# A change to a kernel

A Trainium2 kernel in raw Bass. Each change is traced through the code before it is run; then its result is given, and at the end why.

## The inputs

From the reference program:

~~~python
D_MODEL = 1024
BATCH = 1
SEQ = 1024
DEPTH = 2
CHUNK = 64
N_A = DEPTH // 2
N_B = DEPTH - N_A
HEAD_DIM = 64
H_A = D_MODEL // HEAD_DIM
D_ATT = H_A * HEAD_DIM
Q_BLOCK = 128
H_B = D_MODEL // HEAD_DIM
KV_B = 4
GROUP_B = H_B // KV_B
WINDOW = 128
N_WIN_CHUNKS = WINDOW // CHUNK
D_FF = 2816
CONV_W = 3
EPS = 1e-6
NEG = -1e30
kernel_name = "yoco_fox_swa_sink_convffn_adaln"
_drawn_inputs = setup_inputs
def setup_inputs(seed: int = 0) -> dict:
    key = jax.random.key(seed)
    ks = jax.random.split(key, 24)
    D = D_MODEL
    nrm = jax.random.normal
    f32 = jnp.float32
    return {
        "x": nrm(ks[0], (BATCH, SEQ, D), f32),
        "c": nrm(ks[1], (BATCH, D), f32),
        "ada_w": nrm(ks[2], (DEPTH, D, 6 * D), f32) * (0.5 * D ** -0.5),
        "ada_b": nrm(ks[3], (DEPTH, 6 * D), f32) * 0.02,
        "norm1_g": 1.0 + 0.02 * nrm(ks[4], (DEPTH, D), f32),
        "norm2_g": 1.0 + 0.02 * nrm(ks[5], (DEPTH, D), f32),
        "a_w_in": nrm(ks[6], (N_A, D, 3 * D_ATT + H_A), f32) * D ** -0.5,
        "a_b_f": 2.0 + 0.5 * nrm(ks[7], (N_A, H_A), f32),
        "a_w_o": nrm(ks[8], (N_A, D_ATT, D), f32) * D_ATT ** -0.5,
        "kv_ada_w": nrm(ks[9], (D, 2 * D), f32) * (0.5 * D ** -0.5),
        "kv_ada_b": nrm(ks[10], (2 * D,), f32) * 0.02,
        "kv_norm_g": 1.0 + 0.02 * nrm(ks[11], (D,), f32),
        "kv_w": nrm(ks[12], (D, 2 * KV_B * HEAD_DIM), f32) * D ** -0.5,
        "b_w_q": nrm(ks[13], (N_B, D, H_B * HEAD_DIM), f32) * D ** -0.5,
        "b_sinks": nrm(ks[14], (N_B, H_B), f32),
        "b_w_o": nrm(ks[15], (N_B, H_B * HEAD_DIM, D), f32) * (H_B * HEAD_DIM) ** -0.5,
        "ffn_w_up": nrm(ks[16], (DEPTH, D, 2 * D_FF), f32) * D ** -0.5,
        "ffn_conv_w": nrm(ks[17], (DEPTH, CONV_W, 2 * D_FF), f32) * CONV_W ** -0.5,
        "ffn_conv_b": nrm(ks[18], (DEPTH, 2 * D_FF), f32) * 0.02,
        "ffn_w_down": nrm(ks[19], (DEPTH, D_FF, D), f32) * D_FF ** -0.5,
        "final_g": 1.0 + 0.02 * nrm(ks[20], (D,), f32),
    }
def setup_inputs(seed=0):
    import zlib
    import numpy as np
    out = dict(_drawn_inputs(seed))
    spreads = {}
    factors = {'norm1_g': 8.0,
     'norm2_g': 6.618,
     'kv_ada_b': 8.0,
     'kv_norm_g': 8.0,
     'b_sinks': 4.38,
     'ffn_conv_b': 7.198,
     'final_g': 2.937}
    for name, (base, spread) in spreads.items():
        noise = np.random.default_rng([zlib.crc32(name.encode()), seed]).standard_normal(out[name].shape)
        drawn = base * np.exp(spread * noise) if base else spread * noise
        out[name] = __import__('jax').numpy.asarray(drawn.astype(out[name].dtype))
    for name, factor in factors.items():
        out[name] = (out[name] * factor).astype(out[name].dtype)
    return out
~~~

## The kernel

This version passes the check below. Parts that the changes do not touch are left out, as marked.

~~~python
from contextlib import ExitStack
import numpy as np
import concourse.bass as bass
from concourse import mybir
F32 = mybir.dt.float32
F32R = mybir.dt.float32r
ALU = mybir.AluOpType
ACT = mybir.ActivationFunctionType
P = 128
D = 1024
S = 1024
HALF = 512
KT = D // P
# ... lines 14 to 16 left out
CH = 64
FF = 2816
FT = FF // P
NG = 4
EPS = 1e-6
NEG = -1e30
# ... lines 23 to 31 left out
RAW = 2
SPL = 3
M_SH1, M_SC1, M_G1, M_SH2, M_SC2, M_G2 = (8 * i for i in range(6))
M_L1 = 48
M_KV = 96
G_N1, G_N2, G_KV, G_FIN = 0, 16, 32, 40
# ... lines 38 to 52 stand in the diff
def task_span(t):
# ... lines 54 to 64 stand in the diff
    elif g < NG - 1:
        fill, done, first = FILL_2, 0, 8 * g + 8
    else:
# ... lines 68 to 74 left out
def program(nc, x_t, c_t, ada_w, kv_ada_w, mod_b, gains, w_stream, w_f, b_f, sinks, conv, ident, mask,
            stair, alibi, out_t):
    ctx = ExitStack()
    with ctx:
# ... lines 79 to 82 left out
        def sem(name):
            return ctx.enter_context(nc.semaphore(name))
        H = at("H", [P, KT, 2, S], F32R, 0)
        ada_raw0 = at("ada_raw0", [P, 4, KT, 512], F32, 0)
        X = at("X", [P, KT, S], F32, 64)
        w_raw = at("w_raw", [P, RAW, 1024], F32, 96)
        w_spl = at("w_spl", [P, SPL, 2, 1024], F32R, 104)
# ... lines 90 to 110 left out
        wf_raw = at("wf_raw", [P, KT, 16], F32, 204)
        tri = at("tri", [P, P], F32, 204.5)
        mask_f = at("mask_f", [P, P], F32, 205)
        ada_acc0 = at("ada_acc0", [P, 4, 512], F32, 160)
        nF16 = at("nF16", [16, S], F32, 200)
# ... lines 116 to 136 left out
        CB = 215.5
        id_f = at("id_f", [P, P], F32, CB + 0.0)
        id_r = at("id_r", [P, P], F32R, CB + 0.5)
# ... lines 140 to 142 left out
        modb = at("modb", [P, 112], F32, CB + 2.5)
        gain = at("gain", [P, 48], F32, CB + 3.0)
        coef = at("coef", [P, 48], F32, CB + 3.25)
        conv_s = at("conv_s", [P, 2, 2 * FT, 4], F32, CB + 3.5)
        bf_s = at("bf_s", [P, 16], F32, CB + 5.0)
        sink_s = at("sink_s", [P, 8], F32, CB + 5.125)
        c_s = at("c_s", [P, KT], F32, CB + 5.1875)
# ... lines 150 to 162 left out
        BK = [ctx.enter_context(nc.psum_tensor(f"bank{i}", [P, 4, HALF], F32)) for i in range(2)]
        def bank(i, lo=0, hi=HALF):
            return BK[i // 4][:, i % 4, lo:hi]
        def pair(i):
            return BK[i // 4][:, i % 4:i % 4 + 2, :].rearrange("p a b -> p (a b)")
# ... lines 168 to 170 left out
        dF = nc.dram_tensor("scratch_f", [16, S], F32).ap()
        raw_in = [sem(f"raw_in{i}") for i in range(RAW)]
        w_hi = sem("w_hi")
# ... lines 174 to 185 stand in the diff
        ada_ps = sem("ada_ps")
        ada_ev = sem("ada_ev")
# ... lines 188 to 196 left out
        z_v = sem("z_v")
        z_a = sem("z_a")
        f_ps = sem("f_ps")
# ... lines 200 to 204 left out
        qk_lo = sem("qk_lo")
        v_ps = sem("v_ps")
        v_hi = sem("v_hi")
        v_lo = sem("v_lo")
# ... lines 209 to 214 left out
        p_exp = sem("p_exp")
        p_hi = sem("p_hi")
        p_lo = sem("p_lo")
        pv_ps = sem("pv_ps")
# ... lines 219 to 260 left out
        N_ADA_A = 4 + 4 * NG
        ADA_STEPS_A, ADA_IN_A = 8 * 4 * NG, 32 * 4 * NG
# ... lines 263 to 266 left out
                (G_N1 + 8, M_L1 + M_SC1, M_L1 + M_SH1), (G_N2 + 8, M_L1 + M_SC2, M_L1 + M_SH2)]
        def q_bank(hp, hh):
            return 6 + hh if hp else hh
# ... lines 270 to 281 stand in the diff
                sp.dma_start(w_raw[:, u % RAW, :], w_stream[pos]).then_inc(raw_in[u % RAW], 16)
            load(0, 0, None)
            load(1, 1, None)
# ... lines 285 to 293 stand in the diff
                    load(it * 6 + u, u, it * 6 + u - 1)
            for pos in range(W_TILES // 6 * 6, W_TILES):
                load(pos, pos, pos - 1)
        @block.gpsimd
        def _(pool):
            def split(pos, u, raw_value, free):
                pool.wait_ge(raw_in[u % RAW], raw_value)
# ... lines 301 to 310 stand in the diff
                hi, lo = wvg[:, 4 * pos:4 * pos + 4, 0, 0:256], wvg[:, 4 * pos:4 * pos + 4, 1, 0:256]
                pool.tensor_scalar(hi, raw, 1.0, 1.0, ALU.mult, ALU.mult).then_inc(w_hi, 1)
                pool.wait_ge(w_hi, pos + 1)
                pool.tensor_tensor(lo, raw, hi.bitcast(F32), ALU.subtract).then_inc(w_ready, 1)
# ... lines 315 to 324 stand in the diff
                pool.memset(KL[b][64:96].bitcast(F32), 1.0).then_inc(rows_set, 1)
                pool.wait_ge(rows_set, 2 * b + 1)
# ... lines 327 to 332 left out
            split(5, 5, 16 * 3, 3)
# ... lines 334 to 339 left out
        def _(pe):
            def product(dst, stat, mov, ks=range(KT), release=0):
                for k in ks:
                    for a, b in ((0, 0), (0, 1), (1, 0)):
                        last = pe.matmul(dst, stat(k, a), mov(k, b), start=(k == 0 and a + b == 0),
                                         stop=(k == KT - 1 and a == 1))
                        if release:
                            last.then_inc(w_used, release)
                            release = 0
                return last
# ... lines 350 to 353 left out
            def ada_cols(acc, cols, need, slot_bank, col0, steps=ada_step):
                pe.wait_ge(steps, need)
                for j in range(cols):
                    last = pe.matmul(bank(slot_bank, col0 + j, col0 + j + 1), acc[:, j * P:j * P + P],
                                     one_s[:], start=True, stop=True)
                last.then_inc(ada_ps, 1)
            def over_partitions(src, first, last_one, release=0):
                for hh in range(2):
                    last = pe.matmul(bank(hh), ones[:], src[:, hh * HALF:hh * HALF + HALF], start=first, stop=last_one)
                    if hh == 0 and release:
                        last.then_inc(w_used, release)
                last.then_inc(sum_ps, 1)
            def square_sum(n, release=0):
                pe.wait_ge(ss_done, 7 * n)
                over_partitions(ss, True, False, release)
# ... lines 369 to 381 stand in the diff
                pe.wait_ge(h_lo, k + 1)
                for tt in range(8):
                    for a, b in ((0, 0), (0, 1), (1, 0)):
                        last = pe.matmul(bank(tt, 0, 272), H[:, k, a, tt * P:tt * P + P], wvg[:, k, b, :],
                                         start=(k == 0 and a + b == 0), stop=(k == KT - 1 and a == 1))
                        if k + tt + a + b == 0:
                            last.then_inc(w_used, 2)
# ... lines 389 to 396 stand in the diff
                        pe.wait_ge(v_lo, n + 1)
                    pe.wait_ge(w_ready, pos + 1)
                last = product(bank(4 + n if n < 4 else 6 + n % 2), w_tile(pos), h_cols(hh * HALF, HALF), [k],
# ... lines 400 to 408 stand in the diff
            for i in range(7):
                last = pe.matmul(bank(2, (i + 1) * 16, P), ones[:], lf[:, i, None, :].to_broadcast([P, 7 - i, 16]),
# ... lines 411 to 437 stand in the diff
                elif c == 1:
                    pe.wait_ge(ada_ev, ada_done)
                    if h:
                        pe.wait_ge(s_read, NM * h)
                else:
                    pe.wait_ge(s_read, NM * h + c - 1)
                i, half = MAXIMA[c]
                k0 = half * HALF
                n = min(HALF, (i + 1) * P - k0)
                diagonal = half == i // 4
                last = pe.matmul(bank(c % 2, 0, n), QS[pp][:, e, i * P:i * P + P], KS[pp][:, e, k0:k0 + n],
                                 start=True, stop=True)
                if diagonal:
                    last = pe.matmul(bank(c % 2, n - P, n), id_r[:], mask_r[:], start=False, stop=True,
                                     skip_group_check=True)
                last.then_inc(m_ps, 1)
            def turn_max(h):
                pe.wait_ge(nm_done, 3 * h + 3)
                pe.transpose(bank(0, 0, P)[0:16], nmx[h % 2][:], id_f[:]).then_inc(mt_ps, 1)
            def score(g, T):
                h, t = 4 * g + T // NT, T % NT
                pp, e, n_task = h // 2 % 2, h % 2, 4 * NT * g + T
                c, kb = TASKS[t]
                lo, n = task_span(t)
                if t == 0:
# ... lines 463 to 471 stand in the diff
                                  start=True, stop=False)
                if T == 0:
# ... lines 474 to 477 left out
                diagonal = kb >= 4 * c
                last = pe.matmul(bank(b, 0, n), KL[pp][:, e, kb * P:kb * P + P], QM[pp][:, e, lo:lo + n],
                                 start=False, stop=True)
                if diagonal:
                    last = pe.matmul(bank(b, 0, P), mask_r[:], id_r[:], start=False, stop=True,
                                     skip_group_check=True)
                last.then_inc(s_ps, 1)
            def value(g, T):
                h, t = 4 * g + T // NT, T % NT
                hl, n_task = T // NT, 4 * NT * g + T
                c, kb = TASKS[t]
# ... lines 489 to 494 stand in the diff
                e = hl % 2
                high = V[:, kb, hl // 2, e:e + 2, :].rearrange("p a b -> p (a b)")
                low = V[:, kb, hl // 2, 3 + e:5 + e, :].rearrange("p a b -> p (a b)")
                slot = n_task % 3
                pe.matmul(dst, high, PH[slot][:, 0:n], start=(kb == 0), stop=False, skip_group_check=True)
# ... lines 500 to 536 stand in the diff
                w0 = [W_OUT_A, W_OUT_B][layer]
                for m in range(8):
                    pe.wait_ge(w_ready, w0 + m + 1)
                    if m >= 2:
                        pe.wait_ge(wo_ev, 8 * layer + m - 1)
                    for k in range(KT):
                        if m == 0:
                            pe.wait_ge(o_lo, 8 * layer + k + 1)
                        for hh in range(2):
# ... lines 546 to 548 left out
            def ffn(layer):
                w0 = W_FFN[layer]
                u0 = 2 * FT * layer
                def first_pair():
                    pe.wait_ge(w_ready, w0 + 2)
# ... lines 554 to 559 left out
                def up_tile(slot, gv, pos, before, release=1):
                    pe.wait_ge(w_ready, pos + 1)
# ... lines 562 to 588 left out
                def body(it, ada, ada_before):
                    pos = it * 6 + (w0 - 2)
# ... lines 591 to 600 left out
                def body1():
                    pos = w0 + 4
# ... lines 603 to 712 left out
        def _(act):
# ... lines 714 to 724 left out
            def root(n):
                nc.scalar.preload_act_table_set("natural_log_exp_and_others")
                act.wait_ge(sum_ps, 8 + 2 * n)
                nc.scalar.activation(rstd[:], pair(0), ACT.Ln, bias=eps_s[:], scale=1.0 / D).then_inc(rt_done, 1)
                act.wait_ge(rt_done, n + 1)
                nc.scalar.activation(rstd[:], rstd[:], ACT.Exp, scale=-0.5).then_inc(rs_done, 1)
            def modulate(hn, used=None):
                sh = MODS[hn][2]
                for k in range(KT):
# ... lines 734 to 736 left out
                    a, b = coef[:, 8 * hn + k:8 * hn + k + 1], mods[:, sh + k:sh + k + 1]
                    nc.scalar.activation(hf[:, k % 2], tn[:, k % 2], ACT.Identity, scale=a, bias=b)
# ... lines 739 to 748 stand in the diff
            act.wait_ge(gate_in, 48)
            nc.scalar.activation(mask_r[:], mask_f[:], ACT.Copy)
            nc.scalar.activation(wvg[:, :, 0, 256:272], wf_raw[:], ACT.Copy).then_inc(const_r, 1)
# ... lines 752 to 754 left out
                              ).then_inc(nf_in[h % 2], 16)
            def load_ada(piece, half):
# ... lines 757 to 763 stand in the diff
                if is_k:
                    nc.scalar.activation(KS[pp][64:128, e, cols], rows, ACT.Copy)
                    nc.scalar.activation(KS[pp][0:64, e, cols], rows, ACT.Copy).then_inc(qk_hi, 1)
                else:
# ... lines 768 to 775 stand in the diff
                h, n_task = 4 * g + T // NT, 4 * NT * g + T
                c, kb = TASKS[T % NT]
                n = task_span(T % NT)[1]
                act.wait_ge(s_ps, n_task + 1)
                if n_task >= 3:
                    act.wait_ge(pv_ps, n_task - 2)
                nc.scalar.activation(PF[n_task % 3][:, 0:n], bank(4 + n_task % 2, 0, n), ACT.Exp,
                                     bias=negFT[:, kb, h:h + 1]).then_inc(p_exp, 1)
            def high_task(g, T):
                n_task = 4 * NT * g + T
                n = task_span(T % NT)[1]
                act.wait_ge(p_exp, n_task + 1)
                nc.scalar.activation(PH[n_task % 3][:, 0:n], PF[n_task % 3][:, 0:n], ACT.Copy).then_inc(p_hi, 1)
            def log_sums(chunk):
                h, c = chunk // 2, chunk % 2
                act.wait_ge(pv_ps, NT * h + 4 + 8 * c)
# ... lines 792 to 796 left out
            def inverse_sums(chunk):
# ... lines 798 to 818 left out
            def o_high(k):
                act.wait_ge(o_in[k % 4], 16 * (k // 4 + 1))
                nc.scalar.activation(H[:, k, 0], O_rawA[:, k % 4], ACT.Copy).then_inc(o_hi, 1)
            load_ada(0, 0)
            act.wait_ge(z_v, 2)
            v_high(0, 0)
            v_high(0, 1)
            act.wait_ge(z_v, 3)
            nc.scalar.activation(ze[:], za[:], ACT.Exp, scale=-1.0).then_inc(z_a, 1)
            act.wait_ge(z_a, 1)
# ... lines 829 to 865 stand in the diff
                        load_negf(4 * g + 2)
# ... lines 867 to 876 stand in the diff
                        load_o(T - 25)
                    if g == NG - 1 and T in (31, 33, 35, 37):
                        o_high((T - 31) // 2)
                    if g == NG - 1 and T in (34, 36, 38):
# ... lines 881 to 883 left out
                    if g == NG - 1 and T in (41, 43, 45):
                        o_high((T - 41) // 2 + 4)
# ... lines 886 to 892 stand in the diff
            inverse_sums(31)
            act.wait_ge(o_add, 32)
            nc.scalar.activation(H[:, 7, 0, HALF:S], O_st[:, HALF:S], ACT.Copy).then_inc(o_hi, 1)
            def out_proj():
# ... lines 897 to 900 left out
                for k in range(8):
                    act.wait_ge(o_in[k % 4], 16 * (O_IN_A[k % 4] + k // 4 + 1))
                    nc.scalar.activation(H[:, k, 0], O_raw[:, k % 4], ACT.Copy).then_inc(o_hi, 1)
# ... lines 904 to 912 left out
            def ffn(layer):
                u0, d0 = 2 * FT * layer, 88 * layer
                def tap(s, gv, tile, ut, low_need=None):
# ... lines 916 to 918 left out
                    dst = (cG if gv == 0 else cV)[:, s]
# ... lines 920 to 1003 left out
            for u in range(35):
# ... lines 1005 to 1019 left out
                if u >= 3:
                    v = u - 3
                    act.wait_ge(pvB_ps, v + 1)
                    for e in range(2):
                        if 2 * v + e >= 2:
                            act.wait_ge(o_addB, 2 * v + e - 1)
                        src = bank(4 + v % 2)[64 - 64 * e:128 - 64 * e].rearrange("p (n e q) -> p n e q", e=2, q=CH)
# ... lines 1027 to 1050 left out
        def _(dve):
# ... lines 1052 to 1065 left out
            def scaled(hn, k, free):
                if k >= 2:
                    dve.wait_ge(free, (8 * hn if hn < 5 else 0) + k - 1)
                V_.tensor_tensor(tn[:, k % 2], X[:, k], rstd[:], ALU.mult).then_inc(t_done, 1)
            def low(hn, k):
                dve.wait_ge(h_hi, 8 * hn + k + 1)
                V_.tensor_tensor(H[:, k, 1], hf[:, k % 2], H[:, k, 0].bitcast(F32), ALU.subtract).then_inc(h_lo, 1)
# ... lines 1073 to 1078 left out
            def ada_steps(acc, raw, first, ks=range(KT), steps=ada_step):
                for k in ks:
                    if k == 0:
                        V_.tensor_scalar(acc, raw(k), c_act[:, 0:1], None, ALU.mult).then_inc(steps, 1)
                    else:
                        dve.wait_ge(steps, first + k)
                        V_.scalar_tensor_tensor(acc, raw(k), c_act[:, k:k + 1], acc, ALU.mult,
                                                ALU.add).then_inc(steps, 1)
# ... lines 1087 to 1089 left out
            dve.wait_ge(cact_done, 1)
            def ada0_mods(j):
                dve.wait_ge(ada_ps, j + 1)
# ... lines 1093 to 1100 stand in the diff
            dve.wait_ge(ada_ev, 4)
            coefficients(0)
            dve.wait_ge(const_r, 1)
            V_.tensor_tensor(wvg[:, :, 1, 256:272], wf_raw[:], wvg[:, :, 0, 256:272].bitcast(F32),
                             ALU.subtract).then_inc(vg_in, 1)
            dve.wait_ge(rs_done, 1)
            modulate(0)
            V_.tensor_tensor(sel[0:16, :], id_f[0:16, 0:8], id_f[0:16, 8:16], ALU.add)
# ... lines 1109 to 1115 stand in the diff
            dve.wait_ge(v_ps, 8)
            for b in range(2):
                V_.tensor_tensor(zb[:, 4 * b:4 * b + 4, :], BK[b][:, :, 256:272],
                                 bf_s[:, None, :].to_broadcast([P, 4, 16]), ALU.add).then_inc(z_v, 1)
            dve.wait_ge(z_v, 2)
            V_.scalar_tensor_tensor(za[:], zb[:], -1.0, zb[:], ALU.mult, ALU.max).then_inc(z_v, 1)
            v_low(0, 0)
            v_low(0, 1)
            dve.wait_ge(z_v, 3)
            V_.tensor_scalar(zb[:], zb[:], 0.0, None, ALU.min).then_inc(z_v, 1)
            dve.wait_ge(z_v, 4)
            dve.wait_ge(z_a, 2)
            V_.tensor_tensor(lf[:], zb[:], zl[:], ALU.subtract).then_inc(z_v, 1)
# ... lines 1129 to 1135 stand in the diff
                if is_k:
                    V_.tensor_tensor(KL[pp][0:64, e, cols], rows, KS[pp][0:64, e, cols].bitcast(F32),
                                     ALU.subtract).then_inc(qk_lo, 1)
                else:
                    V_.scalar_tensor_tensor(QS[pp][64:128, e, cols], rows, QSCALE, QS[pp][0:64, e, cols].bitcast(F32),
                                            ALU.mult, ALU.subtract).then_inc(qk_lo, 1)
            def row_max(h, c):
                i, half = MAXIMA[c]
                k0 = half * HALF
                n = min(HALF, (i + 1) * P - k0)
                dve.wait_ge(m_ps, NM * h + c + 1)
                if c == 0:
                    dve.wait_ge(nf_in[h % 2], 16 * (h // 2 + 1))
                V_.tensor_tensor_reduce(bank(c % 2, 0, n), bank(c % 2, 0, n), negF[:, h % 2, k0:k0 + n], 1.0, NEG,
                                        ALU.add, ALU.max, mx[h % 2][:, i + 4 * half:i + 4 * half + 1]
                                        ).then_inc(s_read, 1)
            def negate_max(h):
# ... lines 1153 to 1156 left out
                V_.tensor_scalar(nm[:, 0:8].bitcast(F32R), m[:, 0:8], -1.0, None, ALU.mult).then_inc(nm_done, 1)
                dve.wait_ge(nm_done, 3 * h + 2)
                V_.scalar_tensor_tensor(nm[:, 8:16], m[:, 0:8], -1.0, nm[:, 0:8], ALU.mult,
                                        ALU.subtract).then_inc(nm_done, 1)
            def max_rows(h):
                dve.wait_ge(mt_ps, h + 1)
                V_.tensor_tensor(QM[h // 2 % 2][64:80, h % 2, :].rearrange("p (i q) -> p i q", i=8),
                                 bank(0, 0, P)[0:16][:, None, :].to_broadcast([16, 8, P]),
                                 sel[0:16, :, None].to_broadcast([16, 8, P]), ALU.mult).then_inc(m_rows, 1)
            def low_task(g, T):
                n_task = 4 * NT * g + T
                n = task_span(T % NT)[1]
                dve.wait_ge(p_hi, n_task + 1)
                V_.tensor_tensor(PL[n_task % 3][:, 0:n], PF[n_task % 3][:, 0:n], PH[n_task % 3][:, 0:n].bitcast(F32),
                                 ALU.subtract).then_inc(p_lo, 1)
            def normalize(chunk):
# ... lines 1173 to 1177 left out
                V_.tensor_tensor(O_st[64 * e:64 * e + 64, c * HALF:c * HALF + HALF], bank(2 + chunk % 2)[64 * e:64 * e + 64],
                                 rec[64 * c:64 * c + 64, :], ALU.mult).then_inc(o_add, 1)
# ... lines 1180 to 1183 left out
            def ada_one(piece, k):
                if k % 4 == 0:
                    dve.wait_ge(ada_in, 32 * piece + 16 * (k // 4 + 1))
                ada_steps(ada_acc_a[:], lambda k: ada_raw_a[:, k % 4, :], 8 * piece, ks=[k])
            def ada_mods(piece):
                dve.wait_ge(ada_ps, 4 + piece + 1)
                V_.tensor_tensor(mods[:, 16 + 2 * piece:18 + 2 * piece], bank(1, 0, 2),
                                 modb[:, 16 + 2 * piece:18 + 2 * piece], ALU.add).then_inc(ada_ev, 1)
# ... lines 1192 to 1229 stand in the diff
                for T in range(4 * NT):
                    hl, t = T // NT, T % NT
                    if T:
                        low_task(g, T - 1)
                    if t == 0 and hl:
                        ada_mods(4 * g + hl - 1)
# ... lines 1236 to 1252 stand in the diff
            ada_mods(4 * NG - 1)
            normalize(31)
            dve.wait_ge(o_hi, 8)
            V_.tensor_tensor(H[:, 7, 1], O_st[:], H[:, 7, 0].bitcast(F32), ALU.subtract).then_inc(o_lo, 1)
            def out_proj(layer):
                n = 1 + 2 * layer
                gc = M_G1 + M_L1 * layer
                for k in range(8 if layer else 0):
                    dve.wait_ge(o_hi, 8 * layer + k + 1)
                    V_.tensor_tensor(H[:, k, 1], O_raw[:, k % 4], H[:, k, 0].bitcast(F32),
                                     ALU.subtract).then_inc(o_lo, 1)
                for m in range(8):
                    dve.wait_ge(wo_ps, 8 * layer + m + 1)
                    dve.wait_ge(x_in[m // 2], 32 + 16 * layer)
                    V_.scalar_tensor_tensor(X[:, m], pair(4 + 2 * (m % 2)), mods[:, gc + m:gc + m + 1], X[:, m],
                                            ALU.mult, ALU.add).then_inc(wo_ev, 1)
                    if m:
                        add_squares(n)(m - 1)
            def ffn(layer):
                u0, d0, gc = 2 * FT * layer, 88 * layer, M_G2 + M_L1 * layer
                def taps(s, gv, tile, ut):
                    dst = (cG if gv == 0 else cV)[:, s]
                    src = pair(2 * gv)
                    par = conv_s[:, layer, :, :]
                    dve.wait_ge(cv0, ut + 1)
                    V_.scalar_tensor_tensor(dst[:, 1:S], src[:, 0:S - 1], par[:, tile, 1:2].rearrange("p a b -> p (a b)"),
                                            dst[:, 1:S], ALU.mult, ALU.add).then_inc(cv1, 1)
# ... lines 1280 to 1374 left out
            for u in range(36):
# ... lines 1376 to 1403 left out
                if u >= 4:
# ... lines 1405 to 1409 left out
                    for e in range(2):
                        src = bank(4 + v % 2)[64 * e:64 * e + 64].rearrange("p (n e q) -> p n e q", e=2, q=CH)
                        dst = O_stB[64 * e:64 * e + 64, v % 4 * 256:v % 4 * 256 + 256].rearrange("p (n q) -> p n q", q=CH)
# ... lines 1413 to 1427 left out
def layout(i):
# ... lines 1429 to 1438 left out
    for g in range(NG):
        pair = [stationary(wq, 2 * g), stationary(wk, 2 * g)]
# ... lines 1441 to 1447 left out
        for it in range(1, FT // 2):
# ... lines 1449 to 1456 left out
    conv = np.stack([np.stack([cols(a["ffn_conv_w"][l][j]) for j in range(3)] + [cols(a["ffn_conv_b"][l])], axis=-1)
                     for l in range(2)], axis=1)
    r = np.arange(P)
    mask = np.where(r[None, :] <= r[:, None], 0.0, NEG).astype(f)
    stair = (np.arange(S)[None, :] >= r[:, None]).astype(f)
# ... lines 1462 to 1489 left out
~~~

## The check

Each version is built for the chip and then run in the instruction-level simulator with its race detector on. The run must end, and the outputs must be finite and agree with the reference within bounds. A version can fail by a data race, a semaphore race, a deadlock, NaN or inf, wrong values, a read of memory that it has not written, or a refusal by the build. The simulator fills memory that was never written with NaN and refuses most reads of bytes that still belong to an earlier tile.

## Change 1, to the kernel above

~~~diff
--- before.py
+++ after.py
@@ -38,15 +38,17 @@
 TASKS = [(0, kb) for kb in range(4)] + [(1, kb) for kb in range(8)]
 NT = len(TASKS)
 LAG = 2
-MAXIMA = [(i, c) for i in range(8) for c in range(1 + i // 4)]
+MAXIMA = [(i, 0) for i in range(8)] + [(i, 1) for i in range(4, 8)]
 NM = len(MAXIMA)
-MAX_V = [2, 2, 2, 2, 2, 2, 0, 0]
-MAX_T = [[2, 1, 1, 1, 1, 1, 1, 1, 1, 2, 0, 0], [0, 0, 0, 1, 2, 2, 2, 2, 2, 1, 0, 0]]
+MAX_V = [0, 0, 0, 4, 4, 4, 0, 0]
+MAX_T = [[2, 1, 1, 1, 1, 1, 1, 2, 2, 0, 0, 0], [0, 0, 0, 2, 2, 2, 2, 2, 2, 0, 0, 0]]
 MAX_T.append(MAX_T[0])
+V_EARLY = 3
+V_TASK = 4 * NT - V_EARLY
 PREFACE = 16
 FILL_1 = [3, 2, 3, 2, 3, 2, 3, 2, 3, 2, 3, 2, 2]
 FILL_1_FIRST = [2] * 8
-FILL_2 = [0] * (2 * NT) + [1, 1, 1, 1, 1, 2] * 2 + [2] * 9
+FILL_2 = [0] * (2 * NT) + [1, 1, 1, 1, 1, 2] * 2 + [3, 2, 2, 2] * 2
 def maxima_at(counts, at):
     a = sum(counts[:at])
     return range(a, a + counts[at])
@@ -54,11 +56,13 @@
     c, kb = TASKS[t]
     lo = max(kb * P, c * HALF)
     return lo, (c + 1) * HALF - lo
+def qk_part(n):
+    return (n % 2, n // 2) if n < 4 else (n % 4 // 2, n % 2)
 def qk_pos(n):
-    pair, half = n // 4, n % 4
+    pair = n // 4
     if pair == 0:
-        return 2 + half // 2
-    return 6 * (pair // 2) + 4 * (pair % 2) + half // 2
+        return 2 + n % 2
+    return 6 * (pair // 2) + 4 * (pair % 2) + n % 4 // 2
 def qk_steps(g, T):
     if T < 2 * NT:
         fill, done, first = (FILL_1, 0, 8 * g + 4) if g else (FILL_1_FIRST, PREFACE, 4)
@@ -174,12 +178,14 @@
         w_ready = sem("w_ready")
         w_used = sem("w_used")
         const_in = sem("const_in")
+        c_in = sem("c_in")
+        id_done = sem("id_done")
         gate_in = sem("gate_in")
         rows_set = sem("rows_set")
         vg_in = sem("vg_in")
         cact_done = sem("cact_done")
         set_done = sem("set_done")
-        ada0_in = [sem(f"ada0_in{i}") for i in range(4)]
+        ada0_in = [sem(f"ada0_in{i}") for i in range(8)]
         ada_in = sem("ada_in")
         ada0_step = sem("ada0_step")
         ada_step = sem("ada_step")
@@ -270,12 +276,6 @@
         block = ctx.enter_context(nc.Block())
         @block.sync
         def _(sp):
-            for dst, src in ((c_s, c_t), (modb, mod_b), (gain, gains), (bf_s, b_f), (sink_s, sinks),
-                             (id_f, ident), (conv_s, conv)):
-                sp.dma_start(dst[:], src).then_inc(const_in, 16)
-            for j in range(4):
-                sp.dma_start(ada_raw0[:, j], ada_w[0].rearrange("(k p) n -> p k n", p=P)[
-                    :, :, 512 * j:512 * j + 512]).then_inc(ada0_in[j], 16)
             def load(pos, u, free):
                 if free is not None:
                     sp.wait_ge(w_ready, free)
@@ -285,9 +285,12 @@
             for j in range(4):
                 sp.dma_start(X[:, 2 * j:2 * j + 2], x_t.rearrange("k p s -> p k s")[
                     :, 2 * j:2 * j + 2]).then_inc(x_in[j], 16)
-            for dst, src in ((wf_raw, w_f), (tri, stair[:, 0:P]), (mask_f, mask)):
-                sp.dma_start(dst[:], src).then_inc(gate_in, 16)
-            for u in range(2, 6):
+            load(2, 2, 1)
+            for j in range(4):
+                for half in range(2):
+                    sp.dma_start(ada_raw0[:, j, 4 * half:4 * half + 4], ada_w[0].rearrange("(k p) n -> p k n", p=P)[
+                        :, 4 * half:4 * half + 4, 512 * j:512 * j + 512]).then_inc(ada0_in[2 * j + half], 16)
+            for u in range(3, 6):
                 load(u, u, u - 1)
             with sp.Fori(1, W_TILES // 6) as it:
                 for u in range(6):
@@ -301,10 +304,15 @@
                 if free is not None:
                     pool.wait_ge(w_used, free)
                 pool.tensor_tensor(pace[:, 0:1], one_s[:], one_s[:], ALU.mult)
-                hi, lo = w_spl[:, u % SPL, 0, :], w_spl[:, u % SPL, 1, :]
-                pool.tensor_scalar(hi, w_raw[:, u % RAW, :], 1.0, 1.0, ALU.mult, ALU.mult).then_inc(w_hi, 1)
+                for q in range(0, 1024, 256):
+                    last = pool.tensor_scalar(w_spl[:, u % SPL, 0, q:q + 256], w_raw[:, u % RAW, q:q + 256], 1.0, 1.0,
+                                              ALU.mult, ALU.mult)
+                last.then_inc(w_hi, 1)
                 pool.wait_ge(w_hi, pos + 1)
-                pool.tensor_tensor(lo, w_raw[:, u % RAW, :], hi.bitcast(F32), ALU.subtract).then_inc(w_ready, 1)
+                for q in range(0, 1024, 256):
+                    last = pool.tensor_tensor(w_spl[:, u % SPL, 1, q:q + 256], w_raw[:, u % RAW, q:q + 256],
+                                              w_spl[:, u % SPL, 0, q:q + 256].bitcast(F32), ALU.subtract)
+                last.then_inc(w_ready, 1)
             def split_vg(pos):
                 pool.wait_ge(raw_in[pos], 16)
                 raw = w_raw[:, pos, :].rearrange("p (k n) -> p k n", n=256)
@@ -315,10 +323,11 @@
             pool.wait_ge(set_done, 1)
             split_vg(0)
             split_vg(1)
-            for u in range(2, 5):
-                split(u, u, 16 * (u // RAW + 1), u - SPL + 1 if u >= SPL else None)
+            split(2, 2, 16 * 2, None)
+            pool.wait_ge(v_ps, 8)
+            split(3, 3, 16 * 2, 1)
+            split(4, 4, 16 * 3, 2)
             pool.wait_ge(w_ready, 5)
-            pool.wait_ge(v_ps, 8)
             for b in range(2):
                 if b:
                     pool.wait_ge(rows_set, 2)
@@ -369,13 +378,11 @@
                 pe.wait_ge(sq_done, 8 * n + 8)
                 over_partitions(sq[:, 1], False, True)
             pe.wait_ge(set_done, 1)
-            for j in range(3):
-                ada_cols(ada_acc0[:, j], 4, 8 * (j + 1), 2 + j, 0, ada0_step)
             for k in range(KT):
                 pe.wait_ge(sq_done, k + 1)
                 over_partitions(sq[:, k % 2], k == 0, k == KT - 1)
-                if k == 1:
-                    ada_cols(ada_acc0[:, 3], 4, 32, 5, 0, ada0_step)
+            for j in range(4):
+                ada_cols(ada_acc0[:, j], 4, 8 * (j + 1), 2 + j, 0, ada0_step)
             pe.wait_ge(w_ready, 2)
             pe.wait_ge(vg_in, 1)
             for k in range(KT):
@@ -389,8 +396,10 @@
                     if k == KT - 1:
                         last.then_inc(v_ps, 1)
             def qk_step(n, k, release=0):
-                pos, hh = qk_pos(n), n % 2
+                pos, hh = qk_pos(n), qk_part(n)[1]
                 if k == 0:
+                    if n >= 8 and n % 8 in (4, 5):
+                        pe.wait_ge(v_lo, 8 * (n // 8) + 7 + n % 2)
                     if n >= 4:
                         pe.wait_ge(qk_lo, 2 * (n - 1))
                     else:
@@ -400,9 +409,8 @@
                                release=release)
                 if k == KT - 1:
                     last.then_inc(qk_ps, 1)
-            for n in range(2):
-                for k in range(KT):
-                    qk_step(n, k)
+            for k in range(KT):
+                qk_step(0, k)
             pe.wait_ge(z_v, 5)
             pe.wait_ge(v_lo, 8)
             pe.matmul(bank(2, 0, P), tri[:], lf[:].rearrange("p a b -> p (a b)"), start=True, stop=True)
@@ -411,27 +419,29 @@
                                  start=False, stop=True, skip_group_check=True)
             last.then_inc(f_ps, 1)
             for k in range(KT):
-                qk_step(2, k, int(k == 0))
+                qk_step(1, k)
             pe.wait_ge(z_v, 6)
             for i in range(8):
                 last = pe.transpose(bank(i // 4, i % 4 * P, i % 4 * P + P)[0:16], negFT[:, i, :], id_f[:])
             last.then_inc(f_ps, 1)
             for k in range(KT):
-                qk_step(3, k)
+                qk_step(2, k)
             def v_step(g, tt):
                 if tt == 0:
                     pe.wait_ge(w_ready, 6 * g + 4)
                 if tt < 2:
-                    pe.wait_ge(p_exp, 4 * NT * g - 1 + tt)
+                    pe.wait_ge(qk_lo, 2 * (8 * g + 3 + tt))
                 else:
                     pe.wait_ge(v_lo, 8 * g + tt - 1)
-                product(bank(4 + tt % 2, 0, 256), lambda k, a: H[:, k, a, tt * P:tt * P + P],
+                product(bank(6 + tt % 2, 0, 256), lambda k, a: H[:, k, a, tt * P:tt * P + P],
                         lambda k, b: w_spl[:, 2 - k // 4 * 2, b, (k % 4) * 256:(k % 4) * 256 + 256]).then_inc(v_ps, 1)
             def maximum(h, c, ada_done):
                 pp, e = h // 2 % 2, h % 2
+                if h == 0 and c % 4 == 0:
+                    pe.wait_ge(qk_lo, 4 + c // 2)
                 if c == 0:
-                    pe.wait_ge(qk_lo, 2 * (4 * (h // 2) + 4))
                     if h:
+                        pe.wait_ge(qk_lo, 2 * (4 * (h // 2) + 4))
                         pe.wait_ge(m_rows, h)
                     else:
                         pe.wait_ge(z_v, 7)
@@ -463,9 +473,7 @@
                     pe.wait_ge(m_rows, h + 1)
                 if n_task == 0:
                     pe.wait_ge(rows_set, 6)
-                if T < 2:
-                    pe.wait_ge(v_lo, 8 * g + 7 + T)
-                else:
+                if n_task >= 2:
                     pe.wait_ge(p_exp, n_task - 1)
                 b = 4 + n_task % 2
                 first = pe.matmul(bank(b, 0, n), KS[pp][:, e, kb * P:kb * P + P], QS[pp][:, e, lo:lo + n],
@@ -489,6 +497,8 @@
                 lo, n = task_span(t)
                 chunk = 2 * h + c
                 pe.wait_ge(p_lo, n_task + 1)
+                if T < NT:
+                    pe.wait_ge(v_lo, 8 * g + kb + 1 if g else 8)
                 if kb == 0 and chunk >= 2:
                     pe.wait_ge(o_add, chunk - 1)
                 dst = bank(2 + chunk % 2, lo - c * HALF, HALF)
@@ -500,37 +510,40 @@
                 pe.matmul(dst, low, PH[slot][:, 0:n], start=False, stop=False, skip_group_check=True)
                 pe.matmul(dst, high, PL[slot][:, 0:n], start=False, stop=(kb >= 4 * c),
                           skip_group_check=True).then_inc(pv_ps, 1)
-            for k in range(4):
-                qk_step(4, k, int(k == 0))
             for c in range(NM):
                 maximum(0, c, 4)
-                qk_step(4 + (4 + c) // KT, (4 + c) % KT)
+                if c < 4:
+                    qk_step(3, 2 * c, int(c == 0))
+                    qk_step(3, 2 * c + 1)
+                else:
+                    for i in (2 * c - 8, 2 * c - 7):
+                        qk_step(4 + i // KT, i % KT, int(i == 0))
             turn_max(0)
             for g in range(NG):
-                for tt in range(8 if g else 0):
-                    for c in list(maxima_at(MAX_V, tt))[0:1]:
+                for tt in range(V_EARLY, 8) if g else ():
+                    v_step(g, tt)
+                    if tt < V_EARLY + LAG:
+                        value(g - 1, 4 * NT - LAG + tt - V_EARLY)
+                    for c in maxima_at(MAX_V, tt):
                         maximum(4 * g, c, 4 + 4 * g)
-                    v_step(g, tt)
-                    for c in list(maxima_at(MAX_V, tt))[1:]:
-                        maximum(4 * g, c, 4 + 4 * g)
-                    if tt < LAG:
-                        value(g - 1, 4 * NT - LAG + tt)
                     if tt == 6:
                         turn_max(4 * g)
                 for T in range(4 * NT):
                     hl, t = T // NT, T % NT
                     score(g, T)
+                    if T >= LAG:
+                        value(g, T - LAG)
                     if hl < 3:
                         for c in maxima_at(MAX_T[hl], t):
                             maximum(4 * g + hl + 1, c, 4 + 4 * g + hl)
-                    if T >= LAG:
-                        value(g, T - LAG)
                     if hl < 3 and t == 10:
                         turn_max(4 * g + hl + 1)
                     if t == 11:
                         ada_cols(ada_acc_a, 2, 8 * (4 * g + hl + 1), 1, 0)
                     for n, k in qk_steps(g, T):
                         qk_step(n, k)
+                    if g < NG - 1 and T >= V_TASK:
+                        v_step(g + 1, T - V_TASK)
             for T in range(4 * NT - LAG, 4 * NT):
                 value(NG - 1, T)
             def out_proj(layer):
@@ -739,10 +752,16 @@
                     if used is not None:
                         act.wait_ge(used, k + 1)
                     nc.scalar.activation(H[:, k, 0], tn[:, k % 2], ACT.Identity, scale=a, bias=b).then_inc(h_hi, 1)
-            act.wait_ge(const_in, 16 * 7)
+            act.dma_start(c_s[:], c_t).then_inc(c_in, 16)
+            for dst, src in ((modb, mod_b), (gain, gains), (id_f, ident), (bf_s, b_f), (sink_s, sinks), (conv_s, conv)):
+                act.dma_start(dst[:], src).then_inc(const_in, 16)
+            for dst, src in ((wf_raw, w_f), (tri, stair[:, 0:P]), (mask_f, mask)):
+                act.dma_start(dst[:], src).then_inc(gate_in, 16)
+            act.wait_ge(c_in, 16)
             nc.scalar.activation(c_act[:], c_s[:], ACT.Silu).then_inc(cact_done, 1)
             act.wait_ge(set_done, 1)
-            nc.scalar.activation(id_r[:], id_f[:], ACT.Copy)
+            act.wait_ge(const_in, 16 * 6)
+            nc.scalar.activation(id_r[:], id_f[:], ACT.Copy).then_inc(id_done, 1)
             for k in range(8):
                 squares(0)(k)
             root(0)
@@ -757,7 +776,7 @@
                 act.dma_start(ada_raw_a[:], ada_w[0].rearrange("(k p) n -> p k n", p=P)[
                     :, 4 * half:4 * half + 4, 2048 + 256 * piece:2304 + 256 * piece]).then_inc(ada_in, 16)
             def qk_high(n, e):
-                pp, is_k, hh = n // 4 % 2, n // 2 % 2, n % 2
+                pp, (is_k, hh) = n // 4 % 2, qk_part(n)
                 act.wait_ge(qk_ps, n + 1)
                 rows = bank(4 + n if n < 4 else 6 + n % 2)[64 * e:64 * e + 64]
                 cols = slice(hh * HALF, hh * HALF + HALF)
@@ -768,8 +787,10 @@
                     nc.scalar.activation(QM[pp][0:64, e, cols], rows, ACT.Copy, scale=QSCALE)
                     nc.scalar.activation(QS[pp][0:64, e, cols], rows, ACT.Copy, scale=QSCALE).then_inc(qk_hi, 1)
             def v_high(g, j):
-                b, tt = (4 + j % 2, j) if g else ((4 + j) % 8, (4 + j) % 8)
+                b, tt = (6 + j % 2, j) if g else ((4 + j) % 8, (4 + j) % 8)
                 act.wait_ge(v_ps, 8 * g + (j if g else tt) + 1)
+                if g:
+                    act.wait_ge(pv_ps, 4 * NT * g - 7 + j)
                 nc.scalar.activation(V[:, tt, :, 0:3:2, :], bank(b, 0, 256).rearrange("p (a e d) -> p a e d", a=2, e=2),
                                      ACT.Copy).then_inc(v_hi, 1)
             def exp_task(g, T):
@@ -829,37 +850,36 @@
             nc.scalar.activation(zl[:], ze[:], ACT.Ln, bias=one_s[:]).then_inc(z_a, 1)
             for j in range(2, 8):
                 v_high(0, j)
-            for n in range(3):
+            for n in range(2):
                 qk_high(n, 0)
                 qk_high(n, 1)
             act.wait_ge(z_v, 7)
             act.dma_start(dF, nF16[:]).then_inc(f_out, 16)
-            qk_high(3, 0)
-            qk_high(3, 1)
             act.wait_ge(f_out, 16)
             load_negf(0)
             load_negf(1)
-            for n in (4, 5):
+            for n in (2, 3, 4, 5):
                 qk_high(n, 0)
                 qk_high(n, 1)
             for g in range(NG):
-                for tt in range(8 if g else 0):
-                    if tt == 0:
-                        high_task(g - 1, 4 * NT - 1)
+                for tt in range(V_EARLY, 8) if g else ():
+                    if tt == V_EARLY:
+                        v_high(g, tt - 1)
                     v_high(g, tt)
-                    if tt in (3, 4):
-                        (log_sums, inverse_sums)[tt - 3](8 * g - 1)
-                    if tt == 6:
+                    if tt in (4, 5):
+                        (log_sums, inverse_sums)[tt - 4](8 * g - 1)
+                    if tt == 7:
                         send_head(4 * g - 1)
                 for T in range(4 * NT):
                     hl, t = T // NT, T % NT
                     exp_task(g, T)
-                    if T:
-                        high_task(g, T - 1)
+                    high_task(g, T)
                     for n in qk_done(g, T):
                         qk_high(n, 0)
                     for n in qk_done(g, T - 1) if T else []:
                         qk_high(n, 1)
+                    if g < NG - 1 and T > V_TASK:
+                        v_high(g + 1, T - V_TASK - 1)
                     behind(g, T)
                     if T == 1 and 4 * g + 2 < NH:
                         act.wait_ge(s_read, NM * (4 * g + 1))
@@ -867,10 +887,10 @@
                     if t == 10 and hl < 3 and 4 * g + hl + 3 < NH:
                         act.wait_ge(s_read, NM * (4 * g + hl + 2))
                         load_negf(4 * g + hl + 3)
-                    if t == 5:
+                    if t == 4:
                         act.wait_ge(ada_step, 8 * (4 * g + hl) + 4)
                         load_ada(4 * g + hl, 1)
-                    if t == 11 and 4 * g + hl + 1 < 4 * NG:
+                    if t == 10 and 4 * g + hl + 1 < 4 * NG:
                         act.wait_ge(ada_step, 8 * (4 * g + hl + 1))
                         load_ada(4 * g + hl + 1, 0)
                     if g == NG - 1 and T in (25, 26, 27, 28):
@@ -886,7 +906,6 @@
             for j in range(4):
                 act.dma_start(X[:, 2 * j:2 * j + 2], x_t.rearrange("k p s -> p k s")[
                     :, 2 * j:2 * j + 2]).then_inc(x_in[j], 16)
-            high_task(NG - 1, 4 * NT - 1)
             act.wait_ge(o_add, 31)
             nc.scalar.activation(H[:, 7, 0, 0:HALF], O_st[:, 0:HALF], ACT.Copy)
             log_sums(31)
@@ -1093,8 +1112,12 @@
                 V_.tensor_tensor(mods[:, 4 * j:4 * j + 4], bank(2 + j, 0, 4), modb[:, 4 * j:4 * j + 4],
                                  ALU.add).then_inc(ada_ev, 1)
             for j in range(4):
-                dve.wait_ge(ada0_in[j], 16)
-                ada_steps(ada_acc0[:, j], lambda k: ada_raw0[:, j, k, :], 8 * j, steps=ada0_step)
+                for half in range(2):
+                    dve.wait_ge(ada0_in[2 * j + half], 16)
+                    ada_steps(ada_acc0[:, j], lambda k: ada_raw0[:, j, k, :], 8 * j, ks=range(4 * half, 4 * half + 4),
+                              steps=ada0_step)
+                if j == 1:
+                    dve.wait_ge(id_done, 1)
                 if j:
                     ada0_mods(j - 1)
             ada0_mods(3)
@@ -1109,7 +1132,7 @@
             for b in range(2):
                 V_.memset(QM[b][64:128].bitcast(F32), 0.0)
             def v_low(g, j):
-                b, tt = (4 + j % 2, j) if g else ((4 + j) % 8, (4 + j) % 8)
+                b, tt = (6 + j % 2, j) if g else ((4 + j) % 8, (4 + j) % 8)
                 dve.wait_ge(v_hi, 8 * g + j + 1)
                 V_.tensor_tensor(V[:, tt, :, 3:6:2, :], bank(b, 0, 256).rearrange("p (a e d) -> p a e d", a=2, e=2),
                                  V[:, tt, :, 0:3:2, :].bitcast(F32), ALU.subtract).then_inc(v_lo, 1)
@@ -1129,7 +1152,7 @@
             for j in range(2, 8):
                 v_low(0, j)
             def qk_low(n, e):
-                pp, is_k, hh = n // 4 % 2, n // 2 % 2, n % 2
+                pp, (is_k, hh) = n // 4 % 2, qk_part(n)
                 dve.wait_ge(qk_hi, 2 * n + e + 1)
                 rows = bank(4 + n if n < 4 else 6 + n % 2)[64 * e:64 * e + 64]
                 cols = slice(hh * HALF, hh * HALF + HALF)
@@ -1192,38 +1215,38 @@
             def o_low(k):
                 dve.wait_ge(o_hi, k + 1)
                 V_.tensor_tensor(H[:, k, 1], O_rawA[:, k % 4], H[:, k, 0].bitcast(F32), ALU.subtract).then_inc(o_lo, 1)
-            for n in range(2):
-                qk_low(n, 0)
-                qk_low(n, 1)
+            qk_low(0, 0)
+            qk_low(0, 1)
             dve.wait_ge(f_ps, 1)
             V_.tensor_scalar(negFT[:].rearrange("p a b -> p (a b)"), bank(2, 0, P), -1.0, None,
                              ALU.mult).then_inc(z_v, 1)
+            qk_low(1, 0)
+            qk_low(1, 1)
+            dve.wait_ge(f_ps, 2)
+            V_.tensor_copy(nF16[:], BK[0][0:16, 0:2, :].rearrange("p a b -> p (a b)")).then_inc(z_v, 1)
             qk_low(2, 0)
             qk_low(2, 1)
-            dve.wait_ge(f_ps, 2)
-            V_.tensor_copy(nF16[:], BK[0][0:16, 0:2, :].rearrange("p a b -> p (a b)")).then_inc(z_v, 1)
-            qk_low(3, 0)
-            qk_low(3, 1)
             for c in range(NM):
                 row_max(0, c)
+                if c == 5:
+                    qk_low(3, 0)
+                    qk_low(3, 1)
             negate_max(0)
             max_rows(0)
             for n in (4, 5):
                 qk_low(n, 0)
                 qk_low(n, 1)
             for g in range(NG):
-                for tt in range(8 if g else 0):
-                    if tt == 0:
+                for tt in range(V_EARLY, 8) if g else ():
+                    if tt == V_EARLY:
                         low_task(g - 1, 4 * NT - 1)
                         ada_mods(4 * g - 1)
-                    for c in list(maxima_at(MAX_V, tt))[0:1]:
+                        v_low(g, tt - 1)
+                    v_low(g, tt)
+                    for c in maxima_at(MAX_V, tt):
                         row_max(4 * g, c)
-                    v_low(g, tt)
-                    for c in list(maxima_at(MAX_V, tt))[1:]:
-                        row_max(4 * g, c)
-                    if tt == 4:
+                    if tt == 5:
                         normalize(8 * g - 1)
-                    if tt == 5:
                         negate_max(4 * g)
                     if tt == 6:
                         max_rows(4 * g)
@@ -1236,17 +1259,19 @@
                     if hl < 3:
                         for c in maxima_at(MAX_T[hl], t):
                             row_max(4 * g + hl + 1, c)
-                        if t == 9:
+                        if t == 8:
                             negate_max(4 * g + hl + 1)
                         if t == 10:
                             max_rows(4 * g + hl + 1)
                     behind(g, T)
-                    if t in (1, 2, 3, 4, 7, 8, 9, 10):
-                        ada_one(4 * g + hl, t - 1 - 2 * (t >= 7))
+                    if t in (0, 1, 2, 3, 6, 7, 8, 9):
+                        ada_one(4 * g + hl, t - 2 * (t >= 6))
                     for n in qk_done(g, T):
                         qk_low(n, 0)
                     for n in qk_done(g, T - 1) if T else []:
                         qk_low(n, 1)
+                    if g < NG - 1 and T > V_TASK:
+                        v_low(g + 1, T - V_TASK - 1)
                     if g == NG - 1 and T in (31, 33, 35, 37, 41, 43, 45):
                         o_low((T - 31) // 2 if T < 40 else (T - 41) // 2 + 4)
             low_task(NG - 1, 4 * NT - 1)
~~~

### Trace

1. The diff in order.
- MAXIMA reordered: half 0 for i=0..7, then half 1 for i=4..7. MAX_V, MAX_T and FILL_2 recounted; V_EARLY=3, V_TASK=45.
- `qk_part`/`qk_pos`: pair 0 becomes Q half 0, K half 0, Q half 1, K half 1.
- New sems `c_in`, `id_done`; eight `ada0_in`.
- SP: constants move to the ACT queue; `load(2,2,1)` precedes the split `ada_raw0` loads.
- Pool: splits run in four column pieces; `v_ps` wait precedes split 3.
- PE: `ada_cols` after the square sums; new qk order and releases; V steps in banks 6/7; new waits in `maximum`, `score`, `value`.
- ACT: constants, qk order, V evacuation with a `pv_ps` wait, `high_task` at T, ada loads a task earlier.
- DVE: matching reorder.

2. Constants. Does anyone read `modb`, `gain`, `bf_s` or `id_f` before landing? `cact_done` now follows `c_in` 16 only, which covers just `c_s`. ACT then waits `const_in` 96, the six remaining DMAs in full, before `id_r` and `id_done`. DVE waits `id_done` at j=1, ahead of `ada0_mods(0)`, its first `modb` read; coefficients, `sel` and `bf_s` follow. PE's `id_f` transposes wait `z_v` 6, raised by DVE later. `gate_in` 48 still precedes `mask_r` and `wvg`. Waiting for the total is sound, as the Trainium skill says only the full DMA increments mean that data has landed.

3. `ada_raw0`. SP now stops at `w_ready` 1 first. That comes from `split_vg(0)`, which needs `raw_in[0]` (load 0) and `set_done`, not ada. Piece j, half h fills k=4h..4h+3 and increments `ada0_in[2j+h]`; DVE waits the same one. Step k≥1 waits `ada0_step` 8j+k, so half 1 starts at 8j+4. PE runs square sums (banks 0, 1), then `ada_cols` in banks 2..5; the sums need `set_done` and ACT's squares only, and DVE's wait on `ada_ps` 1 follows. No cycle.

4. Pool pieces. The increments sit on the last of four instructions. Each core runs its share of the instructions in sequence and the last completes when all cores have, so `w_hi` covers all pieces; the low parts read 256-column pieces after that. Loads: `raw_in[0]` 32 for u=2, `raw_in[1]` 32 for u=3, `raw_in[0]` 48 for u=4. `v_ps` 8 comes from the `wvg` loop, which needs no later tile.

5. Pair 0 order and tile release. n=0 and 2 use pos 2; n=1 and 3 use pos 3. `w_used` is 2 after the V loop. The first matmul of n=3 makes 3, after n=2 has finished on pos 2, so split 5 may overwrite slot 2. The first of n=4 (c=4, i=0) makes 4, after n=3 finished. c=4..11 gives i=0..15, thus n=4 and 5 in full: PREFACE 16 agrees.
Banks: n=0..3 in 4..7 with `v_lo` n+1; n=4 (bank 6) waits `qk_lo` 6, covering n=2; n=5 (bank 7) waits 8, covering n=3.

6. Do head 0's maxima read unwritten Q or K? c=0..3 use Q half 0 and K half 0: `qk_lo` 4. c=4..7 add Q half 1: 6. c=8..11 add K half 1: 8. These match `4 + c // 2`. DVE makes 7 and 8 after `row_max(0,5)`; that needs `m_ps` 6, and n=3's matmuls end at c=3, while ACT reaches `qk_high(3)` after the negF loads. PE at c=8 therefore proceeds. ACT's `z_v` 7 needs `qk_low(1)`, whose `qk_high(1)` comes earlier. Closed.

7. Group-loop counts. MAX_V sums to 12; MAX_T rows to 12 and 12. FILL_2 is 24 zeros, 14, then 18: 32 steps, ending at T=43. `qk_steps`' tail is left out; the old list also fell short of 48 entries, so a short list was already handled.

8. V in banks 6/7. For group g, last Q/K users are n=8g+2 (bank 6) and 8g+3 (bank 7). `v_step` 0 waits `qk_lo` 2(8g+3), step 1 waits 2(8g+4). Step tt≥2 waits `v_lo` 8g+tt-1, thus j=tt-2 read. Afterward n=8g+4 waits `v_lo` 8g+7 and n=8g+5 waits 8g+8. These are j=6 and j=7. Banks 4/5 keep only scores, with `p_exp` n_task-1 for the reader two tasks back; tasks 0 and 1 follow `qk_lo` 8 on PE. No collision opens.

9. Does the early V write destroy rows still read by the previous group? V[j] is last read by task 40+j of group g-1, after which `pv_ps` is 48g-7+j: exactly the new ACT wait. j=7 needs 48g, value task 47, issued by PE at tt=4, while ACT reaches it at tt=7. New readers wait `v_lo` 8g+kb+1 for T<12, covering every kb; later heads follow on PE.

10. Is there a cycle across the seam? PE: T=45 step 0, T=46 step 1, T=47 step 2, which needs `v_low(0)`. ACT and DVE do j=0 at T=46, j=1 at T=47, and j=2,3 at tt=3. Step 3 needs `v_lo` 2. Value 46 needs low task 46, done at DVE T=47; value 47 needs low task 47, done at DVE tt=3. `row_max` 0..3 follow `v_low(3)`, whose inputs PE has issued. `log_sums` at tt=4 needs `pv_ps` 48g, `inverse_sums` at 5 feeds `normalize` at 5, `send_head` at 7. `negate_max` at 5 precedes `turn_max` and `max_rows` at 6. It advances.

11. Weight tiles: `v_step` 0 waits `w_ready` 6g+4, now at T=45 of the prior group. The releases under `if T == 0:` are left out. Fills finish no later than before (16 steps by T=36 either way), so a release placed after tile use remains valid; its exact task cannot be read.

12. Ada pieces. k=0 at t=0 overwrites `ada_acc_a` after `ada_mods` waited `ada_ps`, at t=0 or tt=3. k=3 is at t=3, ACT's half 1 load at t=4, k=4 at t=6; k=7 at t=9, next load at t=10. `ada_cols` at t=11 in bank 1 follows `row_max` 11 through `ada_step`. `maximum` c=1 waits `ada_ev`.

13. Exp and high parts: exp waits `pv_ps` n_task-2, freeing slot n_task%3 for PF, PH and, through `p_hi`, PL. `high_task` waits `p_exp` of the same task. The removed final `high_task` is now the loop's T=47. `negate_max` at t=8 follows the last maxima in every row, and `max_rows` at 10 meets PE's `turn_max` at 10.

14. Weighing: every reordered producer keeps a matching wait. The riskiest access is the overwrite of V during the previous group's last tasks, closed by `act.wait_ge(pv_ps, 4 * NT * g - 7 + j)`. The residual doubt is the unseen release task of step 11. The forecast is a pass.

Verdict before the run: it passes the check (chance of passing: 82 in 100).

### Result

The version passed the check. It also gave the right result on a Trainium2 chip.

## Why change 1 passed

A near version failed with a semaphore race:

~~~text
SemaphoreRace: DVE (I-12900) waits for semaphore $113 ada0_in0 >= 16, which can be met by SP (I-150) (incremented it to 16) and also by SP (I-151) (incremented it to 32): on hardware the wait may pass after either.
~~~

From that version to this one:

~~~diff
--- before.py
+++ after.py
@@ -186,5 +186,5 @@
         cact_done = sem("cact_done")
         set_done = sem("set_done")
-        ada0_in = [sem(f"ada0_in{i}") for i in range(4)]
+        ada0_in = [sem(f"ada0_in{i}") for i in range(8)]
         ada_in = sem("ada_in")
         ada0_step = sem("ada0_step")
@@ -290,5 +290,5 @@
                 for half in range(2):
                     sp.dma_start(ada_raw0[:, j, 4 * half:4 * half + 4], ada_w[0].rearrange("(k p) n -> p k n", p=P)[
-                        :, 4 * half:4 * half + 4, 512 * j:512 * j + 512]).then_inc(ada0_in[j], 16)
+                        :, 4 * half:4 * half + 4, 512 * j:512 * j + 512]).then_inc(ada0_in[2 * j + half], 16)
             for u in range(3, 6):
                 load(u, u, u - 1)
@@ -1114,5 +1114,5 @@
             for j in range(4):
                 for half in range(2):
-                    dve.wait_ge(ada0_in[j], 16 * (half + 1))
+                    dve.wait_ge(ada0_in[2 * j + half], 16)
                     ada_steps(ada_acc0[:, j], lambda k: ada_raw0[:, j, k, :], 8 * j, ks=range(4 * half, 4 * half + 4),
                               steps=ada0_step)
~~~

The place easiest to break is the split of each `ada_raw0` piece into two DMAs. SP issues both halves with no wait between them, and DVE starts `ks=range(0, 4)` once the first half has landed. That is a wait on part of the traffic. The kernel keeps it exact with eight semaphores: `.then_inc(ada0_in[2 * j + half], 16)` meets `dve.wait_ge(ada0_in[2 * j + half], 16)`, so each wait has one DMA that can satisfy it.

The near version put both halves on `ada0_in[j]`, with waits of 16 and 32. Its message names `ada0_in0 >= 16`, which SP I-150 and also SP I-151 can meet. The deciding rule stands in the message, and the Trainium skill's DMA page agrees: two DMAs in flight on one semaphore can fill the count with early engine completions, so a wait for the first alone is unsafe when the second's increment is ordered neither after that wait nor after the first's. A chip run of the near version is not run.

`const_in` is shared by six DMAs but awaited only at `16 * 6`, its full total, so no partial count is trusted there. The old code loaded a whole piece by one DMA per semaphore.

The early V write over the previous group's rows is held by `act.wait_ge(pv_ps, 4 * NT * g - 7 + j)`: V[j]'s last reader is task 40+j, whose completion makes exactly that count.

The trace in hindsight. The forecast was right. Step 3 decided the point that the near version breaks: it pairs each half with its own `ada0_in[2j+h]`, though it never asks what a shared semaphore would do. Step 2 states the full-total rule for `const_in`, and step 9 recounts to 48g-7+j as the code does. Step 11 rested on the left-out release lines under `if T == 0:`, and step 7 on the left-out tail of `qk_steps`; the pass settles both doubts for this version.

To carry over. When one DMA is split into parts so that a consumer can start after the first, check that each part has its own semaphore, that the shared one is awaited only at its full total, or that each increment a wait does not count is ordered after that wait or after the increments it counts.
